# A change to a kernel

A Trainium2 kernel in Tile for eight cores. Each change is traced through the code before it is run; then its result is given, and at the end why.

## The inputs

From the reference program:

~~~python
D_MODEL = 1024
BATCH = 1
SEQ = 256
DEPTH = 1
HEAD_DIM = 64
NSA_HEADS = 8
NSA_KV_GROUPS = 2
NSA_REP = NSA_HEADS // NSA_KV_GROUPS
CMP_BLOCK = 32
CMP_STRIDE = 16
CMP_HIDDEN = 128
SLC_BLOCK = 64
SLC_TOP = 16
NSA_WINDOW = 512
NSA_QBLOCK = 64
FORCE_SCORE = 1.0e4
DIL_CONFIGS = ((128, 1), (512, 4), (2048, 16))
DIL_GROUPS = 3
DIL_HEADS_PER_GROUP = 4
DIL_HEADS = DIL_GROUPS * DIL_HEADS_PER_GROUP
DIL_QBLOCK = 128
D_FF = 2816
CONV_WIDTH = 3
RMS_EPS = 1e-6
NEG_INF = -1e30
D_IN = (NSA_HEADS * HEAD_DIM + 6 * NSA_KV_GROUPS * HEAD_DIM + 3 * NSA_HEADS
        + 3 * DIL_HEADS * HEAD_DIM + 2 * D_MODEL)
kernel_name = "hybrid_nsa_dilated_gated_merge"
_drawn_inputs = setup_float32
def setup_float32(seed: int = 0) -> dict:
    key = jax.random.key(0)
    ks = jax.random.split(key, 20)
    f = jnp.float32
    dh = HEAD_DIM
    def nrm(k, shape, scale):
        return jax.random.normal(k, shape, f) * scale
    return {
        "x": jax.random.normal(ks[0], (BATCH, SEQ, D_MODEL), f),
        "g_mix": 1.0 + nrm(ks[1], (DEPTH, D_MODEL), 0.01),
        "w_in": nrm(ks[2], (DEPTH, D_MODEL, D_IN), D_MODEL ** -0.5),
        "pe_cmp_k": nrm(ks[3], (DEPTH, CMP_BLOCK, dh), 0.1),
        "w_cmp_k1": nrm(ks[4], (DEPTH, CMP_BLOCK * dh, CMP_HIDDEN), (CMP_BLOCK * dh) ** -0.5),
        "w_cmp_k2": nrm(ks[5], (DEPTH, CMP_HIDDEN, dh), CMP_HIDDEN ** -0.5),
        "pe_cmp_v": nrm(ks[6], (DEPTH, CMP_BLOCK, dh), 0.1),
        "w_cmp_v1": nrm(ks[7], (DEPTH, CMP_BLOCK * dh, CMP_HIDDEN), (CMP_BLOCK * dh) ** -0.5),
        "w_cmp_v2": nrm(ks[8], (DEPTH, CMP_HIDDEN, dh), CMP_HIDDEN ** -0.5),
        "w_proj_nsa": nrm(ks[9], (DEPTH, NSA_HEADS * dh, D_MODEL), (NSA_HEADS * dh) ** -0.5),
        "w_proj_dil": nrm(ks[10], (DEPTH, DIL_HEADS_PER_GROUP * dh, D_MODEL), (DIL_HEADS_PER_GROUP * dh) ** -0.5),
        "w_out": nrm(ks[11], (DEPTH, D_MODEL, D_MODEL), D_MODEL ** -0.5),
        "g_ffn": 1.0 + nrm(ks[12], (DEPTH, D_MODEL), 0.01),
        "w_up": nrm(ks[13], (DEPTH, D_MODEL, 2 * D_FF), D_MODEL ** -0.5),
        "conv_w": nrm(ks[14], (DEPTH, CONV_WIDTH, D_FF), CONV_WIDTH ** -0.5),
        "conv_b": nrm(ks[15], (DEPTH, D_FF), 0.01),
        "w_down": nrm(ks[16], (DEPTH, D_FF, D_MODEL), D_FF ** -0.5),
        "g_final": 1.0 + nrm(ks[17], (D_MODEL,), 0.01),
    }
def setup_float32(seed=0):
    import zlib
    import numpy as np
    out = dict(_drawn_inputs(seed))
    spreads = {}
    factors = {'g_mix': 8.0,
     'pe_cmp_k': 8.0,
     'pe_cmp_v': 9.743,
     'g_ffn': 30.866,
     'conv_b': 41.613,
     'g_final': 33.064}
    for name, (base, spread) in spreads.items():
        noise = np.random.default_rng([zlib.crc32(name.encode()), seed]).standard_normal(out[name].shape)
        drawn = base * np.exp(spread * noise) if base else spread * noise
        out[name] = __import__('jax').numpy.asarray(drawn.astype(out[name].dtype))
    for name, factor in factors.items():
        out[name] = (out[name] * factor).astype(out[name].dtype)
    return out
def setup_inputs():
    return {k: jnp.asarray(v).astype(jnp.bfloat16) for k, v in setup_float32(0).items()}
~~~

## The kernel

This version passes the check below. Parts that the changes do not touch are left out, as marked.

~~~python
import ml_dtypes
import numpy as np
import concourse.bass as bass
from concourse import mybir
BF = mybir.dt.bfloat16
FH = mybir.dt.float16
F32 = mybir.dt.float32
ACTF = mybir.ActivationFunctionType
ALU = mybir.AluOpType
AX = mybir.AxisListType
GROUPS = [list(range(8))]
BIG = 1.0e30
EPS = 1e-6
DIL = ((128, 1), (512, 4), (2048, 16))
DBASE = 1304
def input_shard_spec():
    ax = ("core_a", "core_b", "hbm")
    return {
        "w_cmp_k1": (None, ax[1:], None),
        "w_cmp_v1": (None, ax[1:], None),
        "pe_cmp_k": (None, ax[1:], None),
        "pe_cmp_v": (None, ax[1:], None),
# ... lines 23 to 31 left out
def _tables():
# ... lines 33 to 36 left out
    md = np.zeros((2, 128, 3, 256))
# ... lines 38 to 48 left out
    tab = np.zeros((8, 128, 20), np.float32)
    dil_sl = (2.0 ** (-8.0 * np.arange(1, 13) / 12)).astype(np.float32).reshape(3, 4)
    for c in range(8):
        p = c // 2
        for i in range(2):
            tab[c, :, i] = -(2.0 ** -(2 * p + i + 1))
        for g in range(3):
            hi = np.float32(ml_dtypes.bfloat16(dil_sl[g, p]))
            tab[c, :, 2 + 2 * g] = -hi
            tab[c, :, 3 + 2 * g] = -np.float32(ml_dtypes.bfloat16(dil_sl[g, p] - hi))
        tab[c, :, 8:12] = cval
        for j in range(4):
            tab[c, 32 * j:32 * j + 32, 13 + 2 * (j % 2) + j // 2] = 0.5
# ... lines 62 to 64 left out
def kernel(tc, ins, outs):
    nc = tc.nc
    V, A, T, G, S = nc.vector, nc.scalar, nc.tensor, nc.gpsimd, nc.sync
# ... lines 68 to 73 left out
    idb_d = nc.inline_tensor(np.eye(128).astype(ml_dtypes.bfloat16), name="t_idb")
    idh_d = nc.inline_tensor(np.eye(128).astype(np.float16), name="t_idh")
    pid = S.partition_id()
    pp = pid // 2
    ss = pid % 2
    gg = pid // 4
# ... lines 80 to 86 left out
    with tc.sbuf_pool(name="sb", bufs=1) as sb, tc.psum_pool(name="ps", bufs=1) as psp:
        def st(name, shape, dt=BF):
            return sb.tile(shape, dt, name=name)
        def ps(shape, dt=F32, tag="ps", bufs=5):
            return psp.tile(shape, dt, name=tag, tag=tag, bufs=bufs)
        def ld(name, shape, src, dt=BF, eng=S):
            t = st(name, shape, dt)
            eng.dma_start(out=t[:], in_=src)
            return t
        xin = ins["x"][0].rearrange("(t p) d -> p t d", p=128)
        win = ins["w_in"][0].rearrange("(p k) c -> p k c", p=128)
        x_sb = st("x_sb", [128, 2, 1024])
        S.dma_start(out=x_sb[:, 0, :], in_=xin[:, 0, :])
        A.dma_start(out=x_sb[:, 1, :], in_=xin[:, 1, :])
        eps = st("eps", [128, 1], F32)
        V.memset(eps[:], EPS)
        dmy = st("dmy", [128, 8], F32)
        A.activation(dmy[:, 0:1], eps[:], ACTF.Exp)
        idh = ld("idh", [128, 128], idh_d[:, :], FH, A)
        gmix_b = ld("gmix_b", [128, 8], ins["g_mix"][0].rearrange("(p k) -> p k", p=128), BF, A)
        wcb = st("wcb", [128, 8, 2, 64])
        S.dma_start(out=wcb[:, :, 0, :], in_=win[:, :, bass.ds(512 + gg * 64, 64)])
        S.dma_start(out=wcb[:, :, 1, :], in_=win[:, :, bass.ds(640 + gg * 64, 64)])
        tab = ld("tab", [128, 20], tab_d[bass.ds(pid, 1), :, :].rearrange("o p c -> (o p) c"), F32)
# ... lines 111 to 124 left out
        md = st("md", [128, 3, 256])
        S.dma_start(out=md[:], in_=md_d[bass.ds(ss, 1), :, :, :].rearrange("o p g k -> (o p) g k"))
        w2 = {n: ld("w2" + n, [128, 64], ins[f"w_cmp_{n}2"][0]) for n in "kv"}
        mcmp = ld("mcmp", [128, 4, 32], mcmp_d[:, :, :])
        def after(dma, what):
            tc.add_manual_dep(dma.ins, what.ins.name, mybir.DependencyInfo(mybir.DependencyClass.Sync, mybir.DependencyReason.DATA),
                              reason="late load")
        wvg = st("wvg", [128, 8, 134])
        S.dma_start(out=wvg[:, :, 128:134], in_=win[:, :, bass.ds(1280 + pp * 6, 6)])
        wm = st("wm", [128, 8, 2, 128])
        cwr = st("cwr", [4, 352])
        wup = st("wup", [128, 8, 2, 352])
        wupi = ins["w_up"][0].rearrange("(k p) c -> p k c", p=128)
        def load_wup(h, j):
            return S.dma_start(out=wup[:, 2 * h:2 * h + 2, j, :], in_=wupi[:, 2 * h:2 * h + 2, bass.ds(2816 * j + pid * 352, 352)])
        def loads_mid(what):
            after(S.dma_start(out=wvg[:, :, 0:64], in_=win[:, :, bass.ds(896 + ss * 256 + gg * 64, 64)]), what)
            S.dma_start(out=wvg[:, :, 64:128], in_=win[:, :, bass.ds(DBASE + 2048 + pp * 64, 64)])
            for j in (1, 0):
                for h in range(2):
                    S.dma_start(out=wm[:, 4 * h:4 * h + 4, j, :], in_=win[:, 4 * h:4 * h + 4, bass.ds(3608 + 1024 * j + pid * 128, 128)])
            idb = ld("idb", [128, 128], idb_d[:, :])
            wdl = ld("wdl", [64, 4, 128], ins["w_proj_dil"][0].rearrange("(k p) c -> p k c", p=64))
            wna = ld("wna", [128, 4, 128], ins["w_proj_nsa"][0].rearrange("(k p) c -> p k c", p=128))
            gffn_b = ld("gffn_b", [128, 1], ins["g_ffn"][0].rearrange("(p o) -> p o", o=1))
            S.dma_start(out=cwr[0:3, :], in_=ins["conv_w"][0])
            S.dma_start(out=cwr[3:4, :], in_=ins["conv_b"][:, :])
            xs = ld("xs", [128, 2, 128], xin[:, :, bass.ds(pid * 128, 128)])
            wo = st("wo", [128, 8, 128])
            wo_src = ins["w_out"][0].rearrange("(k p) c -> p k c", p=128)
            for h in range(2):
                S.dma_start(out=wo[:, 4 * h:4 * h + 4, :], in_=wo_src[:, 4 * h:4 * h + 4, :])
            for j in range(2):
                load_wup(0, j)
            return idb, wdl, wna, gffn_b, xs, wo
        GC = st("GC", [128, 8, 30], F32)
        GD = st("GD", [64, 8, 256], FH)
        G1b = st("G1b", [64, 8, 128])
# ... lines 163 to 165 left out
        GS = st("GS", [128, 8, 2], F32)
        G4 = [st(f"G4_{i}", [128, 8, 256]) for i in range(2)] + [st(f"G4_{2 + t}", [96, 8, 128]) for t in range(2)]
        GF = [st(f"GF_{t}", [128, 8, 1], F32) for t in range(2)]
        G5 = [st(f"G5_{t}", [128, 8, 128]) for t in range(2)]
        every = [GC, GD, G1b, *G1, *G2, *G3, GS, *G4, *GF, *G5]
        with tc.collective(replica_groups=GROUPS, shared_outs=[e[:] for e in every], sems=len(every)) as cc:
            sems = iter(cc.sems)
            def gather(dst, payload):
                sem = next(sems)
                cc.remote_dma_broadcast_einops(dst[:], payload, remote_sem=sem, repeat="R p f -> S p R f")
                cc.wait_inc(sem, 16, acquire=[dst[:]])
            def a2a(dst, payload):
                sem = next(sems)
                cc.remote_dma_broadcast_einops(dst[:], payload, remote_sem=sem, rearrange="R P S F -> S P R F")
                cc.wait_inc(sem, 16, acquire=[dst[:]])
            def warm(n, src, w=256, tag="ps"):
                j = ps([128, 256], tag=tag, bufs=5 if tag == "ps" else 1)
                for _ in range(n):
                    T.matmul(j[:, 0:w], src[:, 0:128], src[:, 0:w], start=True, stop=True)
            E = mybir.EngineType
# ... lines 186 to 202 left out
            hdv = st("hdv", [128, 4, 32])
            ones = st("ones", [128, 128])
            onesh = st("onesh", [128, 128], FH)
            usb = st("usb", [128, 3, 258])
            z8 = st("z8", [128, 8], F32)
            junk_a = st("junk_a", [128, 2, 512])
            junk_v = st("junk_v", [128, 2, 512])
# ... lines 210 to 214 left out
            for t in range(2):
                A.activation(junk_a[:, t, :], x_sb[:, t, 0:512], ACTF.Square, scale=1.0 / 32, accum_out=sqa[:, t:t + 1])
                V.scalar_tensor_tensor(junk_v[:, t, :], x_sb[:, t, 512:1024], 1.0 / 1024, x_sb[:, t, 512:1024], ALU.mult, ALU.mult,
                                       accum_out=sqv[:, t:t + 1])
                V.scalar_tensor_tensor(sq[:, t:t + 1], sqv[:, t:t + 1], EPS, sqa[:, t:t + 1], ALU.add, ALU.add)
                G.tensor_tensor(rs1[:, t:t + 1], sq[:, t:t + 1], nhalf[:, 0:1], ALU.pow)
                if t == 0:
                    V.tensor_copy(gmix[:], gmix_b[:])
            for t in range(2):
                V.tensor_scalar(Drs[:, t, :], idh[:], rs1[:, t:t + 1], None, ALU.mult)
            G.memset(hdk[:], 0.0)
            G.memset(hdv[:], 0.0)
            G.memset(Vp[:], 0.0)
            G.memset(ones[:], 1.0 / 1024)
            G.memset(onesh[:], 1.0)
            G.memset(usb[:, :, 0:2], 0.0)
            G.memset(z8[:], 0.0)
            hT = st("hT", [128, 8, 256], FH)
            pt = [ps([128, 2, 256]) for _ in range(5)]
            where = ((0, 0), (0, 1), (1, 0), (1, 1), (2, 0), (2, 1), (3, 0), (4, 0))
            for t in range(2):
                for k in range(8):
                    T.matmul(pt[where[k][0]][:, where[k][1], t * 128:(t + 1) * 128], x_sb[:, t, k::8], Drs[:, t, :], start=True, stop=True, skip_group_check=True)
            for k in range(8):
                src = pt[where[k][0]][:, where[k][1], :]
                if k in (2, 3, 6):
                    A.activation(hT[:, k, :], src, ACTF.Copy, scale=gmix[:, k:k + 1])
                else:
                    V.tensor_scalar(hT[:, k, :], src, gmix[:, k:k + 1], None, ALU.mult)
            warm(8, wrm, tag="acc")
            pe_ps = ps([128, 8])
            T.matmul(pe_ps[:], pe_b[:], idh[0:8, 0:8], start=True, stop=True)
            pe = st("pe", [128, 8], F32)
            A.activation(pe[:], pe_ps[:], ACTF.Copy)
            def proj(out_ap, w_of_k):
                for n, k in enumerate((0, 2, 1, 3, 4, 6, 5, 7)):
                    T.matmul(out_ap, w_of_k(k), hT[:, k, :], start=(n == 0), stop=(n == 7))
            def projh(out_ap, w_of_k, t):
                for n, k in enumerate((0, 2, 1, 3, 4, 6, 5, 7)):
                    T.matmul(out_ap, w_of_k(k), hT[:, k, t * 128:(t + 1) * 128], start=(n == 0), stop=(n == 7))
            X = st("X", [128, 8, 15], FH)
            pc = ps([128, 272])
            proj(pc[:, 0:256], lambda k: wcb[:, k, :, :])
            dg = st("dg", [128, 8, 128])
            for i in range(2):
                V.tensor_scalar(dg[:, i, :], idh[:], tab[:, i:i + 1], None, ALU.mult)
            V.tensor_tensor(X[:], pc[:, bass.ds(coff_v, 240)].rearrange("p (b l) -> p l b", l=16)[:, 0:8, :],
                            pe[:].rearrange("p (l o) -> p l o", o=1).to_broadcast([128, 8, 15]), ALU.add)
            payc = st("payc", [128, 30], F32)
            payd = st("payd", [64, 2, 2, 2, 256], FH)
            def hidden():
                for kv in range(2):
                    r = slice(64 * kv, 64 * kv + 64)
                    ph = ps([128, 15])
                    for l in range(8):
                        T.matmul(ph[:], w1[r, l, :], X[r, l, :], start=(l == 0), stop=(l == 7))
                    if kv == 0:
                        A.activation(payc[:, 0:15], ph[:], ACTF.Copy)
                    else:
                        V.tensor_copy(payc[:, 15:30], ph[:])
                gather(GC, payc[:])
            def blk_mm(j):
                pb = [ps([128, 128]) for t in range(2)]
                for t in range(2):
                    projh(pb[t][:], lambda k: wblk[:, k, j * 128:(j + 1) * 128], t)
                return pb
            def blk_out(j, pb):
                last = None
                for hh in range(2):
                    r = slice(64 * hh, 64 * hh + 64)
                    s0, s1 = (pb[t][r, :].rearrange("p (o f) -> p o f", o=1).to_broadcast([64, 2, 128]) for t in range(2))
                    A.activation(payd[:, j, hh, :, 0:128], s0, ACTF.Copy, scale=tab[r, 12:13])
                    last = V.tensor_scalar(payd[:, j, hh, :, 128:256], s1, tab[r, 12:13], None, ALU.mult)
                return last
            pb = blk_mm(0)
            blk_out(0, pb)
            for i in range(2, 5):
                V.tensor_scalar(dg[:, i, :], idh[:], tab[:, i:i + 1], None, ALU.mult)
            hidden()
            pb = blk_mm(1)
            for i in range(5, 8):
                V.tensor_scalar(dg[:, i, :], idh[:], tab[:, i:i + 1], None, ALU.mult)
            gate = blk_out(1, pb)
            a2a(GD, payd[:].rearrange("p a b c f -> p (a b c) f"))
            idb, wdl, wna, gffn_b, xs, wo = loads_mid(gate)
            sps = [ps([128, 2, 128 * (t + 1)]) for t in range(2)]
            def bias(t):
                n = 128 * (t + 1)
                for i in range(2):
                    T.matmul(sps[t][:, i, :], dg[:, i, :], mc[:, 256 - n:256], start=(i == 0), stop=False, skip_group_check=True)
# ... lines 305 to 314 left out
            Q = [st(f"Q{t}", [64, 2, 128], FH) for t in range(2)]
            nm = [st(f"nm{t}", [128, 2], F32) for t in range(2)]
            P = [st(f"P{t}", [128, 2, 128 * (t + 1)], FH) for t in range(2)]
# ... lines 318 to 341 left out
                    A.activation(kcT[:], pkc[:], ACTF.Copy, scale=0.5)
            sd = ps([128, 3, 256], tag="sd", bufs=1)
            def dbias(g):
                T.matmul(sd[:, g, :], dg[:, 2 + 2 * g, :], md[:, g, :], start=(g != 1), stop=False, skip_group_check=True)
                T.matmul(sd[:, g, :], dg[:, 3 + 2 * g, :], md[:, g, :], start=False, stop=False, skip_group_check=True)
            dbias(0)
            sc = ps([128, 4, 32])
            for j in range(4):
# ... lines 350 to 364 left out
            A.activation(vc_s[:], pvc[:], ACTF.Copy)
            for g in range(3):
                T.matmul(sd[:, g, :], GD[:, g, bass.ds(ss_pe * 128, 128)], GD[:, 3 + g, :], start=False, stop=True, skip_group_check=True)
            pg = ps([128, 2, 6])
            for t in range(2):
                for k in range(8):
                    T.matmul(pg[:, t, :], hT[:, k, t * 128:(t + 1) * 128], wvg[:, k, 128:134], start=(k == 0), stop=(k == 7), skip_group_check=True)
            tg = st("tg", [128, 2, 6], F32)
            A.activation(tg[:], pg[:], ACTF.Tanh, scale=0.5)
            A.activation(sc_e[:], sc_s[:], ACTF.Exp)
            VC = st("VC", [128, 2, 2, 64])
# ... lines 376 to 379 left out
            G.tensor_scalar(gw[:], tg[:, :, bass.ds(1 + ss_g, 4)][:, :, 0:4:3], 1.0, 0.5, ALU.add, ALU.mult)
            G.tensor_scalar(gcm[:].rearrange("p i t -> p t i"), tg[:, :, 0:6:3], 1.0, None, ALU.add)
            G.tensor_tensor(gcm[:].rearrange("p i t -> p (i t)"), gcm[:].rearrange("p i t -> p (i t)"), tab[:, 8:12], ALU.mult)
            pvt = ps([128, 2, 2, 64], FH)
            for b in range(2):
                for g in range(2):
                    T.transpose(pvt[:, b, g, :], GD[:, 6 + g, b * 128:(b + 1) * 128], idh[0:64, 0:64])
            pvs = []
            for t in range(2):
                pv = ps([128, 128])
                pvs.append(pv)
                for k in range(8):
                    T.matmul(pv[:], hT[:, k, t * 128:(t + 1) * 128], wvg[:, k, 0:128], start=(k == 0), stop=(k == 7))
            nmd = st("nmd", [128, 1], F32)
            r = [st(f"r{t}", [128, 2], F32) for t in range(2)]
            V.reciprocal(r[0][:], l[0][:])
# ... lines 396 to 401 left out
            D = [st(f"D{t}", [128, 2, 128], FH) for t in range(2)]
            PT = [st(f"PT{t}", [128, 2, 128 * (t + 1)], FH) for t in range(2)]
            V.reciprocal(r[1][:], l[1][:])
            for t in range(2):
                for i in range(2):
                    V.tensor_scalar(D[t][:, i, :], idh[:], r[t][:, i:i + 1], gw[:, t, i:i + 1], ALU.mult, ALU.mult)
            lc = st("lc", [128, 4], F32)
            V.tensor_reduce(lc[:], sc_e[:], AX.X, ALU.add)
            V.reciprocal(lc[:], lc[:])
            V.reciprocal(ld_[:], ld_[:])
            Dd = st("Dd", [128, 128], FH)
            V.tensor_scalar(Dd[:], idh[:], ld_[:], None, ALU.mult)
            V.tensor_tensor(lc[:], lc[:], gcm[:].rearrange("p a b -> p (a b)"), ALU.mult)
            Pc = st("Pc", [128, 4, 32], FH)
            V.tensor_tensor(Pc[:], sc_e[:], lc[:].rearrange("p (a o) -> p a o", o=1).to_broadcast([128, 4, 32]), ALU.mult)
            sg = st("sg", [128, 2, 256], F32)
            def merge_mm(j):
                pz = ps([128, 256])
                proj(pz[:], lambda k: wm[:, k, j, :])
                return pz
            def merge_act(j, pz):
                A.activation(sg[:, j, :], pz[:], ACTF.Tanh, scale=0.5)
                G.tensor_scalar(sg[:, j, :], sg[:, j, :], 1.0, 0.5, ALU.add, ALU.mult)
            pps = {}
            def nsa_p(t):
                pps[t] = ps([128, 2, 128 * (t + 1)])
                for i in range(2):
                    for b in range(t + 1):
                        T.matmul(pps[t][:, i, b * 128:(b + 1) * 128], P[t][:, i, b * 128:(b + 1) * 128], D[t][:, i, :],
                                 start=True, stop=True, skip_group_check=True)
            O_ps = ps([128, 256], tag="acc", bufs=1)
            def nsa_pv(t, first=False):
                for i in range(2):
                    for b in range(t + 1):
                        T.matmul(O_ps[:, t * 128:(t + 1) * 128], Vp[:, b, 0, 64 - 64 * i:192 - 64 * i],
                                 PT[t][:, i, b * 128:(b + 1) * 128], start=(first and i == 0), stop=False, skip_group_check=True)
            nsa_p(0)
            nsa_p(1)
            ppd = ps([128, 3, 256], tag="sd", bufs=1)
            for g in range(3):
                for b in range(2):
                    T.matmul(ppd[:, g, b * 128:(b + 1) * 128], Pd[:, g, b * 128:(b + 1) * 128], Dd[:], start=True, stop=True,
                             skip_group_check=True)
            pz1 = merge_mm(1)
            A.activation(Vp[:, :, 1:3, 64:128], pvt[:], ACTF.Copy)
            A.activation(PT[0][:], pps[0][:], ACTF.Copy)
            A.activation(PT[1][:], pps[1][:], ACTF.Copy)
            ptc = ps([128, 128], FH)
            T.transpose(ptc[:], Pc[:].rearrange("p a b -> p (a b)"), idh[:])
            PTd = [st(f"PTd{g}", [128, 2, 128], FH) for g in range(3)]
            V.tensor_copy(PTd[0][:].rearrange("p a b -> p (a b)"), ppd[:, 0, :])
            A.activation(PTd[2][:].rearrange("p a b -> p (a b)"), ppd[:, 2, :], ACTF.Copy)
            V.tensor_copy(PTd[1][:].rearrange("p a b -> p (a b)"), ppd[:, 1, :])
            PTc = st("PTc", [128, 128], FH)
            V.tensor_copy(PTc[:], ptc[:])
            nsa_pv(0, True)
            nsa_pv(1)
            Od = ps([64, 128])
            for n, g in enumerate((0, 2, 1)):
                for b in range(2):
                    T.matmul(Od[:], Vp[:, b, 1 + g, 64:128], PTd[g][:, b, :], start=(n == 0 and b == 0), stop=(n == 2 and b == 1))
            pay1b = st("pay1b", [64, 128])
# ... lines 464 to 466 left out
                T.matmul(O_ps[:, t * 128:(t + 1) * 128], VC[:, t, :, :], PTc[:], start=False, stop=False, skip_group_check=True)
            pay1 = st("pay1", [128, 256])
            gate = V.tensor_copy(pay1[:], O_ps[:])
            for t in range(2):
                gather(G1[t], pay1[:, t * 128:(t + 1) * 128])
            merge_act(1, pz1)
            pz0 = merge_mm(0)
            merge_act(0, pz0)
            A.activation(dmy[:, 2:3], sg[:, 0, 0:1], ACTF.Gelu_apprx_tanh)
# ... lines 476 to 480 left out
            V.tensor_copy(cw[:, 0:2, :], pcw[:, 0:2, :])
            V.tensor_copy(cw[0:96, 2, :], pcw[0:96, 2, :])
            cdg = st("cdg", [128, 9, 128])
            for j in range(9):
                np_ = 128 if j < 6 else 96
                V.tensor_scalar(cdg[0:np_, j, :], idb[0:np_, :], cw[0:np_, j // 3, j % 3:j % 3 + 1], None, ALU.mult)
            warm(8, pay1)
            for h in range(1, 4):
                for j in range(2):
                    after(load_wup(h, j), gate)
            gffn = st("gffn", [128, 1], F32)
            G.tensor_copy(gffn[:], gffn_b[:])
            mb = st("mb", [128, 256], F32)
# ... lines 494 to 501 left out
            for t in range(2):
                h = slice(t * 128, t * 128 + 128)
                ya = ps([128, 128])
                for R in range(8):
                    T.matmul(ya[:], wna[:, R // 2, :], G1[t][:, R, :], start=(R == 0), stop=(R == 7))
                V.tensor_tensor(ma[:, h], ya[:], sg[:, 0, h], ALU.mult)
                V.tensor_tensor(mixed[t][:], ma[:, h], mb[:, h], ALU.add)
                gather(G2[t], mixed[t][:])
            x1p = [ps([128, 128]) for t in range(2)]
            for t in range(2):
                T.matmul(x1p[t][:], xs[:, t, :], idb[:], start=True, stop=False, skip_group_check=True)
            warm(14, mixed[0], 128)
# ... lines 514 to 546 left out
            Rb = st("Rb", [128, 256], F32)
            def wsl(i, k, j):
                if i < 2:
                    return wup[:, k, j, 0:256].rearrange("p (c two) -> p two c", two=2)[:, i, :]
                return wup[:, k, j, 256:352]
            M = (128, 128, 96)
            up, gp, cp = {}, {}, {}
            def mm3(o, i, j, ts=(0, 1)):
                for t in ts:
                    for k in range(8):
                        T.matmul(o[:M[i], t * 128:(t + 1) * 128], wsl(i, k, j), G3[t][:, k, :],
                                 start=(t == ts[0] and k == 0), stop=(t == ts[-1] and k == 7), skip_group_check=True)
            def do_u(i):
                V.tensor_tensor(usb[:M[i], i, 2:258], up[i][:M[i], :], Rb[:M[i], :], ALU.mult)
            def do_conv(i):
                cp[i] = ps([128, 256])
                m = M[i]
                for j in range(3):
                    T.matmul(cp[i][:m, :], cdg[:m, 3 * i + j, :m], usb[:m, i, j:j + 256], start=(j == 0), stop=(j == 2))
            ge = [st(f"ge{i}", [128, 256], F32) for i in range(3)]
            gr = [st(f"gr{i}", [128, 256], F32) for i in range(3)]
            act = [st(f"act{i}", [128, 256]) for i in range(3)]
            def do_gr(i, h=slice(0, 256)):
                V.tensor_tensor(gr[i][:M[i], h], gp[i][:M[i], h], Rb[:M[i], h], ALU.mult)
            def do_act(i, h=slice(0, 256)):
                m = M[i]
                A.activation(ge[i][:m, h], cp[i][:m, h], ACTF.Gelu_apprx_tanh, bias=cw[:m, i, 3:4])
                V.tensor_tensor(act[i][:m, h], gr[i][:m, h], ge[i][:m, h], ALU.mult)
            for i in range(3):
                up[i] = ps([128, 256])
                mm3(up[i], i, 0)
                if i == 0:
                    for t in range(2):
                        T.matmul(rb_ps[:, t * 128:(t + 1) * 128], onesh[:], D2[:, t, :], start=True, stop=True)
                    V.tensor_copy(Rb[:], rb_ps[:])
                do_u(i)
                if i > 0:
                    do_conv(i - 1)
                    do_act(i - 1)
                    gather(G4[i - 1], act[i - 1][:])
                gp[i] = ps([128, 256])
                if i < 2:
                    mm3(gp[i], i, 1)
                    do_gr(i)
                else:
                    gpt = [gp[i], ps([128, 256])]
                    for t in range(2):
                        h = slice(t * 128, t * 128 + 128)
                        mm3(gpt[t], i, 1, (t,))
                        if t == 0:
                            do_conv(i)
                        gp[i] = gpt[t]
                        do_gr(i, h)
                        do_act(i, h)
                        gather(G4[2 + t], act[i][:96, h])
            y = [ps([128, 128], tag="acc", bufs=1), ps([128, 128])]
            mm = []
            for t in range(2):
# ... lines 605 to 616 left out
            pay5 = st("pay5", [128, 2, 128])
            fin = st("fin", [128, 2, 1024])
            sf = st("sf", [128, 4], F32)
            j8 = st("j8", [128, 2, 8], F32)
            for t in range(2):
                A.activation(j5[:, t, :], y[t][:], ACTF.Square, scale=1.0 / 32, accum_out=pf[:, t:t + 1])
                V.tensor_tensor(pay5[:, t, :], y[t][:], gf[:], ALU.mult)
                gather(GF[t], pf[:, t:t + 1])
                gather(G5[t], pay5[:, t, :])
            for t in range(2):
                V.scalar_tensor_tensor(j8[:, t, :], GF[t][:, :, 0], EPS / 8, z8[:], ALU.add, ALU.add, accum_out=sf[:, 2 * t:2 * t + 1])
                G.tensor_tensor(sf[:, 2 * t + 1:2 * t + 2], sf[:, 2 * t:2 * t + 1], nhalf[:, 0:1], ALU.pow)
                V.tensor_scalar(fin[:, t, :].rearrange("p (r c) -> p r c", r=8), G5[t][:], sf[:, 2 * t + 1:2 * t + 2], None, ALU.mult)
                (S if t == 0 else A).dma_start(out=out[0, t * 128:(t + 1) * 128, :], in_=fin[:, t, :])
            ms.__exit__(None, None, None)
~~~

## The check

Each version is built for the chip and then run in the instruction-level simulator with its race detector on. The run must end, and the outputs must be finite and agree with the reference within bounds. A version can fail by a data race, a semaphore race, a deadlock, NaN or inf, wrong values, a read of memory that it has not written, or a refusal by the build. The simulator fills memory that was never written with NaN and refuses most reads of bytes that still belong to an earlier tile. Tile gives a tile its slot at its first write; tiles of one tag take their slots in the order in which the code first writes them, while other ready work may be reordered; a deadlock over slots is found when the kernel is built.

## Change 1, to the kernel above

~~~diff
--- before.py
+++ after.py
@@ -53,9 +53,7 @@
         for i in range(2):
             tab[c, :, i] = -(2.0 ** -(2 * p + i + 1))
         for g in range(3):
-            hi = np.float32(ml_dtypes.bfloat16(dil_sl[g, p]))
-            tab[c, :, 2 + 2 * g] = -hi
-            tab[c, :, 3 + 2 * g] = -np.float32(ml_dtypes.bfloat16(dil_sl[g, p] - hi))
+            tab[c, :, 2 + g] = -dil_sl[g, p]
         tab[c, :, 8:12] = cval
         for j in range(4):
             tab[c, 32 * j:32 * j + 32, 13 + 2 * (j % 2) + j // 2] = 0.5
@@ -138,25 +136,34 @@
         def load_wup(h, j):
             return S.dma_start(out=wup[:, 2 * h:2 * h + 2, j, :], in_=wupi[:, 2 * h:2 * h + 2, bass.ds(2816 * j + pid * 352, 352)])
         def loads_mid(what):
-            after(S.dma_start(out=wvg[:, :, 0:64], in_=win[:, :, bass.ds(896 + ss * 256 + gg * 64, 64)]), what)
-            S.dma_start(out=wvg[:, :, 64:128], in_=win[:, :, bass.ds(DBASE + 2048 + pp * 64, 64)])
+            late = []
+            def lda(t, src):
+                late.append(S.dma_start(out=t, in_=src))
+            lda(wvg[:, :, 0:64], win[:, :, bass.ds(896 + ss * 256 + gg * 64, 64)])
+            lda(wvg[:, :, 64:128], win[:, :, bass.ds(DBASE + 2048 + pp * 64, 64)])
             for j in (1, 0):
                 for h in range(2):
-                    S.dma_start(out=wm[:, 4 * h:4 * h + 4, j, :], in_=win[:, 4 * h:4 * h + 4, bass.ds(3608 + 1024 * j + pid * 128, 128)])
-            idb = ld("idb", [128, 128], idb_d[:, :])
-            wdl = ld("wdl", [64, 4, 128], ins["w_proj_dil"][0].rearrange("(k p) c -> p k c", p=64))
-            wna = ld("wna", [128, 4, 128], ins["w_proj_nsa"][0].rearrange("(k p) c -> p k c", p=128))
-            gffn_b = ld("gffn_b", [128, 1], ins["g_ffn"][0].rearrange("(p o) -> p o", o=1))
-            S.dma_start(out=cwr[0:3, :], in_=ins["conv_w"][0])
-            S.dma_start(out=cwr[3:4, :], in_=ins["conv_b"][:, :])
-            xs = ld("xs", [128, 2, 128], xin[:, :, bass.ds(pid * 128, 128)])
-            wo = st("wo", [128, 8, 128])
-            wo_src = ins["w_out"][0].rearrange("(k p) c -> p k c", p=128)
+                    lda(wm[:, 4 * h:4 * h + 4, j, :], win[:, 4 * h:4 * h + 4, bass.ds(3608 + 1024 * j + pid * 128, 128)])
+            idb = st("idb", [128, 128])
+            wdl = st("wdl", [64, 4, 128])
+            wna = st("wna", [128, 4, 128])
+            gffn_b = st("gffn_b", [128, 1])
+            lda(idb[:], idb_d[:, :])
+            lda(gffn_b[:], ins["g_ffn"][0].rearrange("(p o) -> p o", o=1))
+            lda(cwr[0:3, :], ins["conv_w"][0])
+            lda(cwr[3:4, :], ins["conv_b"][:, :])
+            lda(wdl[:], ins["w_proj_dil"][0].rearrange("(k p) c -> p k c", p=64))
+            lda(wna[:], ins["w_proj_nsa"][0].rearrange("(k p) c -> p k c", p=128))
+            for d in late:
+                after(d, what)
+            return idb, wdl, wna, gffn_b
+        xs = st("xs", [128, 2, 128])
+        wo = st("wo", [128, 8, 128])
+        wo_src = ins["w_out"][0].rearrange("(k p) c -> p k c", p=128)
+        def loads_late(what):
+            after(S.dma_start(out=xs[:], in_=xin[:, :, bass.ds(pid * 128, 128)]), what)
             for h in range(2):
-                S.dma_start(out=wo[:, 4 * h:4 * h + 4, :], in_=wo_src[:, 4 * h:4 * h + 4, :])
-            for j in range(2):
-                load_wup(0, j)
-            return idb, wdl, wna, gffn_b, xs, wo
+                after(S.dma_start(out=wo[:, 4 * h:4 * h + 4, :], in_=wo_src[:, 4 * h:4 * h + 4, :]), what)
         GC = st("GC", [128, 8, 30], F32)
         GD = st("GD", [64, 8, 256], FH)
         G1b = st("G1b", [64, 8, 128])
@@ -203,6 +210,7 @@
             hdv = st("hdv", [128, 4, 32])
             ones = st("ones", [128, 128])
             onesh = st("onesh", [128, 128], FH)
+            dg = st("dg", [128, 5, 128], FH)
             usb = st("usb", [128, 3, 258])
             z8 = st("z8", [128, 8], F32)
             junk_a = st("junk_a", [128, 2, 512])
@@ -218,46 +226,47 @@
                                        accum_out=sqv[:, t:t + 1])
                 V.scalar_tensor_tensor(sq[:, t:t + 1], sqv[:, t:t + 1], EPS, sqa[:, t:t + 1], ALU.add, ALU.add)
                 G.tensor_tensor(rs1[:, t:t + 1], sq[:, t:t + 1], nhalf[:, 0:1], ALU.pow)
+            V.tensor_copy(gmix[:], gmix_b[:])
+            for t in range(2):
+                V.tensor_scalar(Drs[:, t, :], idh[:], rs1[:, t:t + 1], None, ALU.mult)
+            hT = [st(f"hT{t}", [128, 8, 128], FH) for t in range(2)]
+            for t in range(2):
                 if t == 0:
-                    V.tensor_copy(gmix[:], gmix_b[:])
-            for t in range(2):
-                V.tensor_scalar(Drs[:, t, :], idh[:], rs1[:, t:t + 1], None, ALU.mult)
+                    pt = [ps([128, 5, 128], tag="sd", bufs=1), ps([128, 3, 128])]
+                    pk_ = [pt[0][:, k, :] for k in range(5)] + [pt[1][:, k, :] for k in range(3)]
+                    dv = [(0, 5, pt[0])]
+                else:
+                    pt = [ps([128, 4, 128]), ps([128, 3, 128]), ps([128, 1, 128], tag="acc", bufs=1)]
+                    pk_ = [pt[0][:, k, :] for k in range(4)] + [pt[2][:, 0, :]] + [pt[1][:, k, :] for k in range(3)]
+                    dv = [(0, 4, pt[0]), (4, 5, pt[2])]
+                for k in (5, 0, 1, 6, 2, 3, 7, 4):
+                    T.matmul(pk_[k], x_sb[:, t, k::8], Drs[:, t, :], start=True, stop=True, skip_group_check=True)
+                for a, b, src in dv:
+                    V.tensor_tensor(hT[t][:, a:b, :], src[:], gmix[:, a:b].rearrange("p (k o) -> p k o", o=1).to_broadcast([128, b - a, 128]), ALU.mult)
+                for k in range(5, 8):
+                    A.activation(hT[t][:, k, :], pt[1][:, k - 5, :], ACTF.Copy, scale=gmix[:, k:k + 1])
+            for i in range(5):
+                G.tensor_scalar(dg[:, i, :], idh[:], tab[:, i:i + 1], None, ALU.mult)
             G.memset(hdk[:], 0.0)
             G.memset(hdv[:], 0.0)
-            G.memset(Vp[:], 0.0)
-            G.memset(ones[:], 1.0 / 1024)
-            G.memset(onesh[:], 1.0)
+            G.memset(z8[:], 0.0)
             G.memset(usb[:, :, 0:2], 0.0)
-            G.memset(z8[:], 0.0)
-            hT = st("hT", [128, 8, 256], FH)
-            pt = [ps([128, 2, 256]) for _ in range(5)]
-            where = ((0, 0), (0, 1), (1, 0), (1, 1), (2, 0), (2, 1), (3, 0), (4, 0))
-            for t in range(2):
-                for k in range(8):
-                    T.matmul(pt[where[k][0]][:, where[k][1], t * 128:(t + 1) * 128], x_sb[:, t, k::8], Drs[:, t, :], start=True, stop=True, skip_group_check=True)
-            for k in range(8):
-                src = pt[where[k][0]][:, where[k][1], :]
-                if k in (2, 3, 6):
-                    A.activation(hT[:, k, :], src, ACTF.Copy, scale=gmix[:, k:k + 1])
-                else:
-                    V.tensor_scalar(hT[:, k, :], src, gmix[:, k:k + 1], None, ALU.mult)
-            warm(8, wrm, tag="acc")
+            warm(3, wrm, tag="acc")
             pe_ps = ps([128, 8])
             T.matmul(pe_ps[:], pe_b[:], idh[0:8, 0:8], start=True, stop=True)
             pe = st("pe", [128, 8], F32)
             A.activation(pe[:], pe_ps[:], ACTF.Copy)
             def proj(out_ap, w_of_k):
-                for n, k in enumerate((0, 2, 1, 3, 4, 6, 5, 7)):
-                    T.matmul(out_ap, w_of_k(k), hT[:, k, :], start=(n == 0), stop=(n == 7))
+                for t in range(2):
+                    for k in range(8):
+                        T.matmul(out_ap[:, t * 128:(t + 1) * 128], w_of_k(k), hT[t][:, k, :], start=(t == 0 and k == 0),
+                                 stop=(t == 1 and k == 7), skip_group_check=True)
             def projh(out_ap, w_of_k, t):
-                for n, k in enumerate((0, 2, 1, 3, 4, 6, 5, 7)):
-                    T.matmul(out_ap, w_of_k(k), hT[:, k, t * 128:(t + 1) * 128], start=(n == 0), stop=(n == 7))
+                for k in range(8):
+                    T.matmul(out_ap, w_of_k(k), hT[t][:, k, :], start=(k == 0), stop=(k == 7))
             X = st("X", [128, 8, 15], FH)
             pc = ps([128, 272])
             proj(pc[:, 0:256], lambda k: wcb[:, k, :, :])
-            dg = st("dg", [128, 8, 128])
-            for i in range(2):
-                V.tensor_scalar(dg[:, i, :], idh[:], tab[:, i:i + 1], None, ALU.mult)
             V.tensor_tensor(X[:], pc[:, bass.ds(coff_v, 240)].rearrange("p (b l) -> p l b", l=16)[:, 0:8, :],
                             pe[:].rearrange("p (l o) -> p l o", o=1).to_broadcast([128, 8, 15]), ALU.add)
             payc = st("payc", [128, 30], F32)
@@ -288,15 +297,14 @@
                 return last
             pb = blk_mm(0)
             blk_out(0, pb)
-            for i in range(2, 5):
-                V.tensor_scalar(dg[:, i, :], idh[:], tab[:, i:i + 1], None, ALU.mult)
             hidden()
             pb = blk_mm(1)
-            for i in range(5, 8):
-                V.tensor_scalar(dg[:, i, :], idh[:], tab[:, i:i + 1], None, ALU.mult)
             gate = blk_out(1, pb)
             a2a(GD, payd[:].rearrange("p a b c f -> p (a b c) f"))
-            idb, wdl, wna, gffn_b, xs, wo = loads_mid(gate)
+            idb, wdl, wna, gffn_b = loads_mid(gate)
+            G.memset(Vp[:], 0.0)
+            G.memset(ones[:], 1.0 / 1024)
+            G.memset(onesh[:], 1.0)
             sps = [ps([128, 2, 128 * (t + 1)]) for t in range(2)]
             def bias(t):
                 n = 128 * (t + 1)
@@ -342,8 +350,7 @@
                     A.activation(kcT[:], pkc[:], ACTF.Copy, scale=0.5)
             sd = ps([128, 3, 256], tag="sd", bufs=1)
             def dbias(g):
-                T.matmul(sd[:, g, :], dg[:, 2 + 2 * g, :], md[:, g, :], start=(g != 1), stop=False, skip_group_check=True)
-                T.matmul(sd[:, g, :], dg[:, 3 + 2 * g, :], md[:, g, :], start=False, stop=False, skip_group_check=True)
+                T.matmul(sd[:, g, :], dg[:, 2 + g, :], md[:, g, :], start=(g != 1), stop=False, skip_group_check=True)
             dbias(0)
             sc = ps([128, 4, 32])
             for j in range(4):
@@ -368,7 +375,7 @@
             pg = ps([128, 2, 6])
             for t in range(2):
                 for k in range(8):
-                    T.matmul(pg[:, t, :], hT[:, k, t * 128:(t + 1) * 128], wvg[:, k, 128:134], start=(k == 0), stop=(k == 7), skip_group_check=True)
+                    T.matmul(pg[:, t, :], hT[t][:, k, :], wvg[:, k, 128:134], start=(k == 0), stop=(k == 7), skip_group_check=True)
             tg = st("tg", [128, 2, 6], F32)
             A.activation(tg[:], pg[:], ACTF.Tanh, scale=0.5)
             A.activation(sc_e[:], sc_s[:], ACTF.Exp)
@@ -384,12 +391,13 @@
             for b in range(2):
                 for g in range(2):
                     T.transpose(pvt[:, b, g, :], GD[:, 6 + g, b * 128:(b + 1) * 128], idh[0:64, 0:64])
+            G.tensor_copy(Vp[:, :, 1:3, 64:128], pvt[:])
             pvs = []
             for t in range(2):
                 pv = ps([128, 128])
                 pvs.append(pv)
                 for k in range(8):
-                    T.matmul(pv[:], hT[:, k, t * 128:(t + 1) * 128], wvg[:, k, 0:128], start=(k == 0), stop=(k == 7))
+                    T.matmul(pv[:], hT[t][:, k, :], wvg[:, k, 0:128], start=(k == 0), stop=(k == 7))
             nmd = st("nmd", [128, 1], F32)
             r = [st(f"r{t}", [128, 2], F32) for t in range(2)]
             V.reciprocal(r[0][:], l[0][:])
@@ -405,12 +413,12 @@
             for t in range(2):
                 for i in range(2):
                     V.tensor_scalar(D[t][:, i, :], idh[:], r[t][:, i:i + 1], gw[:, t, i:i + 1], ALU.mult, ALU.mult)
+            V.reciprocal(ld_[:], ld_[:])
+            Dd = st("Dd", [128, 128], FH)
+            V.tensor_scalar(Dd[:], idh[:], ld_[:], None, ALU.mult)
             lc = st("lc", [128, 4], F32)
             V.tensor_reduce(lc[:], sc_e[:], AX.X, ALU.add)
             V.reciprocal(lc[:], lc[:])
-            V.reciprocal(ld_[:], ld_[:])
-            Dd = st("Dd", [128, 128], FH)
-            V.tensor_scalar(Dd[:], idh[:], ld_[:], None, ALU.mult)
             V.tensor_tensor(lc[:], lc[:], gcm[:].rearrange("p a b -> p (a b)"), ALU.mult)
             Pc = st("Pc", [128, 4, 32], FH)
             V.tensor_tensor(Pc[:], sc_e[:], lc[:].rearrange("p (a o) -> p a o", o=1).to_broadcast([128, 4, 32]), ALU.mult)
@@ -437,27 +445,25 @@
                                  PT[t][:, i, b * 128:(b + 1) * 128], start=(first and i == 0), stop=False, skip_group_check=True)
             nsa_p(0)
             nsa_p(1)
-            ppd = ps([128, 3, 256], tag="sd", bufs=1)
+            ppd = [ps([128, 2, 256]), ps([128, 1, 256])]
             for g in range(3):
                 for b in range(2):
-                    T.matmul(ppd[:, g, b * 128:(b + 1) * 128], Pd[:, g, b * 128:(b + 1) * 128], Dd[:], start=True, stop=True,
+                    T.matmul(ppd[g // 2][:, g % 2, b * 128:(b + 1) * 128], Pd[:, g, b * 128:(b + 1) * 128], Dd[:], start=True, stop=True,
                              skip_group_check=True)
-            pz1 = merge_mm(1)
-            A.activation(Vp[:, :, 1:3, 64:128], pvt[:], ACTF.Copy)
             A.activation(PT[0][:], pps[0][:], ACTF.Copy)
             A.activation(PT[1][:], pps[1][:], ACTF.Copy)
             ptc = ps([128, 128], FH)
             T.transpose(ptc[:], Pc[:].rearrange("p a b -> p (a b)"), idh[:])
             PTd = [st(f"PTd{g}", [128, 2, 128], FH) for g in range(3)]
-            V.tensor_copy(PTd[0][:].rearrange("p a b -> p (a b)"), ppd[:, 0, :])
-            A.activation(PTd[2][:].rearrange("p a b -> p (a b)"), ppd[:, 2, :], ACTF.Copy)
-            V.tensor_copy(PTd[1][:].rearrange("p a b -> p (a b)"), ppd[:, 1, :])
+            for g in range(2):
+                V.tensor_copy(PTd[g][:].rearrange("p a b -> p (a b)"), ppd[0][:, g, :])
+            A.activation(PTd[2][:].rearrange("p a b -> p (a b)"), ppd[1][:, 0, :], ACTF.Copy)
             PTc = st("PTc", [128, 128], FH)
             V.tensor_copy(PTc[:], ptc[:])
             nsa_pv(0, True)
             nsa_pv(1)
             Od = ps([64, 128])
-            for n, g in enumerate((0, 2, 1)):
+            for n, g in enumerate((0, 1, 2)):
                 for b in range(2):
                     T.matmul(Od[:], Vp[:, b, 1 + g, 64:128], PTd[g][:, b, :], start=(n == 0 and b == 0), stop=(n == 2 and b == 1))
             pay1b = st("pay1b", [64, 128])
@@ -467,8 +473,10 @@
                 T.matmul(O_ps[:, t * 128:(t + 1) * 128], VC[:, t, :, :], PTc[:], start=False, stop=False, skip_group_check=True)
             pay1 = st("pay1", [128, 256])
             gate = V.tensor_copy(pay1[:], O_ps[:])
+            loads_late(gate)
             for t in range(2):
                 gather(G1[t], pay1[:, t * 128:(t + 1) * 128])
+            pz1 = merge_mm(1)
             merge_act(1, pz1)
             pz0 = merge_mm(0)
             merge_act(0, pz0)
@@ -481,13 +489,11 @@
             V.tensor_copy(cw[:, 0:2, :], pcw[:, 0:2, :])
             V.tensor_copy(cw[0:96, 2, :], pcw[0:96, 2, :])
             cdg = st("cdg", [128, 9, 128])
-            for j in range(9):
-                np_ = 128 if j < 6 else 96
-                V.tensor_scalar(cdg[0:np_, j, :], idb[0:np_, :], cw[0:np_, j // 3, j % 3:j % 3 + 1], None, ALU.mult)
-            warm(8, pay1)
-            for h in range(1, 4):
-                for j in range(2):
-                    after(load_wup(h, j), gate)
+            for j in range(6, 9):
+                V.tensor_scalar(cdg[0:96, j, :], idb[0:96, :], cw[0:96, 2, j % 3:j % 3 + 1], None, ALU.mult)
+            warm(4, pay1)
+            for h in range(2):
+                after(load_wup(h, 0), gate)
             gffn = st("gffn", [128, 1], F32)
             G.tensor_copy(gffn[:], gffn_b[:])
             mb = st("mb", [128, 256], F32)
@@ -505,8 +511,10 @@
                 for R in range(8):
                     T.matmul(ya[:], wna[:, R // 2, :], G1[t][:, R, :], start=(R == 0), stop=(R == 7))
                 V.tensor_tensor(ma[:, h], ya[:], sg[:, 0, h], ALU.mult)
-                V.tensor_tensor(mixed[t][:], ma[:, h], mb[:, h], ALU.add)
+                gate2 = V.tensor_tensor(mixed[t][:], ma[:, h], mb[:, h], ALU.add)
                 gather(G2[t], mixed[t][:])
+            for h, j in ((2, 0), (3, 0), (0, 1), (1, 1), (2, 1), (3, 1)):
+                after(load_wup(h, j), gate2)
             x1p = [ps([128, 128]) for t in range(2)]
             for t in range(2):
                 T.matmul(x1p[t][:], xs[:, t, :], idb[:], start=True, stop=False, skip_group_check=True)
@@ -551,11 +559,11 @@
                 return wup[:, k, j, 256:352]
             M = (128, 128, 96)
             up, gp, cp = {}, {}, {}
-            def mm3(o, i, j, ts=(0, 1)):
+            def mm3(o, i, j, ts=(0, 1), own=False):
                 for t in ts:
                     for k in range(8):
                         T.matmul(o[:M[i], t * 128:(t + 1) * 128], wsl(i, k, j), G3[t][:, k, :],
-                                 start=(t == ts[0] and k == 0), stop=(t == ts[-1] and k == 7), skip_group_check=True)
+                                 start=((own or t == 0) and k == 0), stop=((own or t == 1) and k == 7), skip_group_check=True)
             def do_u(i):
                 V.tensor_tensor(usb[:M[i], i, 2:258], up[i][:M[i], :], Rb[:M[i], :], ALU.mult)
             def do_conv(i):
@@ -572,33 +580,48 @@
                 m = M[i]
                 A.activation(ge[i][:m, h], cp[i][:m, h], ACTF.Gelu_apprx_tanh, bias=cw[:m, i, 3:4])
                 V.tensor_tensor(act[i][:m, h], gr[i][:m, h], ge[i][:m, h], ALU.mult)
-            for i in range(3):
+            cv = [st(f"cv{i}", [128, 256], F32) for i in range(2)]
+            def conv_v(i):
+                A.activation(cv[i][:], usb[:, i, 0:256], ACTF.Identity, bias=cw[:, i, 3:4], scale=cw[:, i, 0:1])
+                for j in (1, 2):
+                    V.scalar_tensor_tensor(cv[i][:], usb[:, i, j:j + 256], cw[:, i, j:j + 1], cv[i][:], ALU.mult, ALU.add)
+                A.activation(ge[i][:], cv[i][:], ACTF.Gelu_apprx_tanh)
+            def act_v(i):
+                do_gr(i)
+                V.tensor_tensor(act[i][:], gr[i][:], ge[i][:], ALU.mult)
+                gather(G4[i], act[i][:])
+            for i in range(2):
                 up[i] = ps([128, 256])
-                mm3(up[i], i, 0)
+                gp[i] = ps([128, 256])
                 if i == 0:
+                    mm3(up[0], 0, 0, (0,))
+                    mm3(gp[0], 0, 1, (0,))
+                    mm3(up[0], 0, 0, (1,))
                     for t in range(2):
                         T.matmul(rb_ps[:, t * 128:(t + 1) * 128], onesh[:], D2[:, t, :], start=True, stop=True)
                     V.tensor_copy(Rb[:], rb_ps[:])
+                    mm3(gp[0], 0, 1, (1,))
+                else:
+                    mm3(up[1], 1, 0)
+                    mm3(gp[1], 1, 1)
                 do_u(i)
-                if i > 0:
-                    do_conv(i - 1)
-                    do_act(i - 1)
-                    gather(G4[i - 1], act[i - 1][:])
-                gp[i] = ps([128, 256])
-                if i < 2:
-                    mm3(gp[i], i, 1)
-                    do_gr(i)
-                else:
-                    gpt = [gp[i], ps([128, 256])]
-                    for t in range(2):
-                        h = slice(t * 128, t * 128 + 128)
-                        mm3(gpt[t], i, 1, (t,))
-                        if t == 0:
-                            do_conv(i)
-                        gp[i] = gpt[t]
-                        do_gr(i, h)
-                        do_act(i, h)
-                        gather(G4[2 + t], act[i][:96, h])
+                conv_v(i)
+                act_v(i)
+            i = 2
+            up[i] = ps([128, 256])
+            mm3(up[i], i, 0)
+            do_u(i)
+            gpt = [ps([128, 256]) for t in range(2)]
+            for t in range(2):
+                h = slice(t * 128, t * 128 + 128)
+                mm3(gpt[t], i, 1, (t,), own=True)
+                if t == 0:
+                    do_conv(i)
+                gp[i] = gpt[t]
+                do_gr(i, h)
+                do_act(i, h)
+                gather(G4[2 + t], act[i][:96, h])
+            A.activation(dmy[0:96, 4:5], ge[2][0:96, 255:256], ACTF.Sqrt, scale=0.0, bias=eps[0:96, :])
             y = [ps([128, 128], tag="acc", bufs=1), ps([128, 128])]
             mm = []
             for t in range(2):
@@ -617,6 +640,7 @@
             pay5 = st("pay5", [128, 2, 128])
             fin = st("fin", [128, 2, 1024])
             sf = st("sf", [128, 4], F32)
+            sr = st("sr", [128, 2], F32)
             j8 = st("j8", [128, 2, 8], F32)
             for t in range(2):
                 A.activation(j5[:, t, :], y[t][:], ACTF.Square, scale=1.0 / 32, accum_out=pf[:, t:t + 1])
@@ -625,7 +649,12 @@
                 gather(G5[t], pay5[:, t, :])
             for t in range(2):
                 V.scalar_tensor_tensor(j8[:, t, :], GF[t][:, :, 0], EPS / 8, z8[:], ALU.add, ALU.add, accum_out=sf[:, 2 * t:2 * t + 1])
-                G.tensor_tensor(sf[:, 2 * t + 1:2 * t + 2], sf[:, 2 * t:2 * t + 1], nhalf[:, 0:1], ALU.pow)
-                V.tensor_scalar(fin[:, t, :].rearrange("p (r c) -> p r c", r=8), G5[t][:], sf[:, 2 * t + 1:2 * t + 2], None, ALU.mult)
+                A.activation(sf[:, 2 * t + 1:2 * t + 2], sf[:, 2 * t:2 * t + 1], ACTF.Sqrt)
+                if t == 0:
+                    V.reciprocal(sr[:, 0:1], sf[:, 1:2])
+            for t in range(2):
+                if t == 1:
+                    V.reciprocal(sr[:, 1:2], sf[:, 3:4])
+                V.tensor_scalar(fin[:, t, :].rearrange("p (r c) -> p r c", r=8), G5[t][:], sr[:, t:t + 1], None, ALU.mult)
                 (S if t == 0 else A).dma_start(out=out[0, t * 128:(t + 1) * 128, :], in_=fin[:, t, :])
             ms.__exit__(None, None, None)
~~~

### Trace

1. The diff, hunk by hunk.
- `_tables`: the dilated slope becomes one value in `tab` columns 2 to 4, where hi and lo parts filled 2 to 7.
- Loads: `loads_mid` gates every DMA on `gate`; `xs` and `wo` move to `loads_late`; `wup` is split over `gate` and `gate2`.
- `dg` becomes fp16 `[128, 5, 128]`, written by `G`. `hT` becomes two tiles. `pt` uses tags `sd`, `ps` and `acc`.
- Memsets of `Vp`, `ones`, `onesh` move after `a2a(GD, ...)`.
- `dbias` issues one matmul instead of two.
- `G.tensor_copy(Vp[:, :, 1:3, 64:128], pvt[:])` replaces an `A.activation` copy.
- `Dd` moves before `lc`; `ppd` becomes two `ps` tiles; `pz1` moves after the `G1` gathers.
- `cdg` is written only for j 6 to 8; convolutions 0 and 1 go to `conv_v`.
- The u/g loop is rewritten, with `own` in `mm3`. The tail takes `Sqrt` and `V.reciprocal`.

2. Slope table. Is some column read that is no longer written with a slope? `dg[:, i, :]` takes `tab[:, i:i + 1]` for i = 0 to 4: columns 0 and 1 are NSA, 2 to 4 dilated. `dbias(g)` reads `dg[:, 2 + g, :]`, so 2, 3, 4. Other columns keep their places (8 to 12, 13 up). Precision: one fp16 rounding is about 2^-11 relative, where bf16 hi plus lo carried about 16 bits. `md` entries are partly left out, so the size of the bias error cannot be formed, but large distances come with small weights. This is a small doubt.

3. Late loads. `after(d, what)` names the DMA and `gate`, which is traced before `loads_mid(gate)`. `gate` there is the last `V.tensor_scalar` of `blk_out(1, pb)`, which needs `pb` and `tab` and none of the late loads. No cycle. In `loads_late(gate)` the gate is the `pay1` copy, which depends on `O_ps`; `xs` is first read at `x1p` and `wo` is not printed before that. `wup` pieces: (0,0),(1,0) after `gate`; (2,0),(3,0) and four j = 1 pieces after `gate2`. All eight pairs of h and j are covered, so no part of `wup` is left unwritten.

4. PSUM for `hT`. `pt[0]` for t = 0 is `[128, 5, 128]` fp32 = 2560 bytes, so two banks; `sd` elsewhere is 3 x 256 x 4 = 3072 bytes, also two. Each slice is 512 bytes: k = 3 ends at byte 2048, k = 4 starts there, so none crosses a bank. Banks: `ps` 5, `sd` 2, `acc` 1, total 8. Each matmul has `start=True` and a single write, so clearing bits in a shared bank does not disturb data of completed neighbours. t = 1 takes k 0 to 3 in `pt[0]`, k 4 in `acc`, k 5 to 7 in `pt[1]`. The multiply `V.tensor_tensor` has one PSUM input and `gmix` in SBUF, which is legal. `hT[t]` gets 0 to 4 from V and 5 to 7 from A, so all eight are written.

5. `proj`. With t = 0, k = 0 `start=True` clears the bits of the whole bank; t = 1 columns then have clear bits, so the first write there overwrites and later ones add. Correct, provided both halves sit in one bank: `pc` is 272 x 4 = 1088 bytes, `pz` 1024. Both do.

6. `dg` on the Pool engine: `G.tensor_scalar(dg[:, i, :], idh[:], tab[:, i:i + 1], ...)` has both inputs in SBUF and an SBUF output. Legal.

7. `dbias`. g = 0 and g = 2 start, g = 1 does not. Bank 0 holds g 0 and 1 (bytes 0 to 2047), bank 1 holds g 2. g = 1 finds cleared bits after g = 0's start, then overwrites. The later `stop=True` matmuls add. The flags hold with one matmul instead of two.

8. The new copy: `G.tensor_copy(Vp[:, :, 1:3, 64:128], pvt[:])`. Is each operand legal for its engine? The name `G` is bound by `V, A, T, G, S = nc.vector, nc.scalar, nc.tensor, nc.gpsimd, nc.sync`. `Vp` is written by `G.memset(Vp[:], 0.0)` and used as stationary operand, so SBUF. The source is `pvt = ps([128, 2, 2, 64], FH)`, and `ps` returns `psp.tile(...)` from `tc.psum_pool(name="ps", bufs=1)`. It is filled by `T.transpose(pvt[:, b, g, :], ...)`, and TensorE writes only to PSUM. So the Pool engine is given a PSUM read operand. The Trainium skill's page "PSUM — Partial Sum Buffer" says that GpSimd has no PSUM port and that any GpSimd op with a PSUM operand fails the back end's verifier. The engine is named outright, not chosen through an engine-agnostic call, so nothing reroutes it. The instruction is emitted unconditionally. Its other printed Pool neighbours, such as `G.tensor_scalar(gw[:], tg[...])` and `G.tensor_tensor(gcm...)`, take SBUF tiles `tg`, `gcm`, `tab`; this is the only added Pool access to PSUM. The question ends in a fault at the build.

9. `ppd`. `ppd[g // 2][:, g % 2, ...]`: g = 0, 1 in tile 0 (2048 bytes, one bank), g = 2 in tile 1 plane 0. `PTd` reads match. `ps` order around it: `pvt`, `pv0`, `pv1`, `pps0`, `pps1`, then `ppd0` needs the slot of `pvt`, released after the copy of step 8, traced earlier. `ppd1` needs `pv0`, whose readers are partly left out. No printed cycle.

10. `cdg`: `do_conv(2)` reads j = 6 to 8 and rows below 96, all written. `conv_v(i)` uses tap j with `usb[:, i, j:j + 256]` and `cw[:, i, j]`, bias column 3 in the Identity: the same three taps. `usb` columns 0:2 are memset, the rest written by `do_u`.

11. `mm3` for i = 0: ts = (0,) starts at t = 0; ts = (1,) starts nothing and finds clear bits in columns 128 to 255. For i = 2, `own=True` restarts in separate `gpt` tiles, each read only in its half. Correct.

12. Tail: `sf` column 2t goes through Sqrt to 2t + 1; `sr` is its reciprocal. The EPS sum is 8 x EPS/8. Square scale 1/32 gives the mean. `sr[:, 1:2]` is written before the t = 1 multiply. Legal and finite.

13. Weighing. The table rounding of step 2 is a slight doubt that would matter only in a run. Step 8 is certain on every schedule and is met before any simulation: a GpSimd instruction with a PSUM source. The forecast is that the build refuses the kernel on `G.tensor_copy(Vp[:, :, 1:3, 64:128], pvt[:])`.

Verdict before the run: the build refuses it (chance of passing: 3 in 100).

### Result

The version was refused by the build.

~~~text
ValueError: I-525 (InstTensorCopy): ins[0], tensor 'ps_520', is in PSUM, which the Pool engine (nc.gpsimd) cannot read or write, and the compiler refuses it. Issue this instruction on nc.vector or nc.scalar, or give it a tensor in SBUF
~~~

## Trying a fix

Step 8 already found this fault: `ps_520` is `pvt`, the fp16 tile from `ps`, and ins[0] of I-525 is the source of `G.tensor_copy(Vp[:, :, 1:3, 64:128], pvt[:])`. The repair must give this copy to an engine that reaches PSUM; no other printed Pool instruction has a PSUM operand.

~~~diff
--- before.py
+++ after.py
@@ -392,5 +392,5 @@
                 for g in range(2):
                     T.transpose(pvt[:, b, g, :], GD[:, 6 + g, b * 128:(b + 1) * 128], idh[0:64, 0:64])
-            G.tensor_copy(Vp[:, :, 1:3, 64:128], pvt[:])
+            A.activation(Vp[:, :, 1:3, 64:128], pvt[:], ACTF.Copy)
             pvs = []
             for t in range(2):
~~~

ScalarE reads fp16 from PSUM, and the kernel before the change used this same instruction, so the refusal should go. At its early place the copy needs only the transposes and the memset of `Vp`, so it can free the slot of `pvt` before `ppd` asks for one, and no slot is added. What remains is a second fault hidden by the first: slots around `rb_ps` in left-out lines, or the fp16 slopes. Neither looks likely. Chance of passing: 86 in 100.

The patched version passed the check.

The run confirms that ScalarE may take `pvt` from PSUM and that neither the slots nor the fp16 slopes, the two risks named in the forecast, fail the check; the patched version was not run on a chip. The patch cures the fault for the check. It gives up only the placement of this copy on Pool, keeps its early position and the rest of the change, and adds no wait by hand. The forecast's "must" is too strict: the message also allows the copy to stay on Pool if its source is a tensor in SBUF, which would take a first copy out of PSUM on Vector or Scalar.

## Why change 1 failed

The rule that decides the case is that GpSimd has no PSUM access and an operand there is refused. The build's message states it, and so does the Trainium skill's page "PSUM — Partial Sum Buffer". Before the change, the same copy was `A.activation(Vp[:, :, 1:3, 64:128], pvt[:], ACTF.Copy)` on ScalarE, which may read PSUM; that protected it.

On a chip. The build refuses this version, so no program exists and nothing reaches a chip.

The trace in hindsight. Step 8 decided it, by the binding of `G` and the pool of `pvt`. Two steps need correcting. Step 3 says "`wo` is not printed before that"; `wo` is declared by `wo = st("wo", [128, 8, 128])` and written in `loads_late`, both printed before `x1p`. What holds is that no printed line reads it before `x1p`. Step 9 says of `pv0` "whose readers are partly left out": no line that reads `pvs` is printed at all. Its slot order recounts correctly over the printed lines, but some lines between the `pv` loop and `nsa_p` are left out, so it rests on a guess. Step 2 left the slope rounding open because `md` is partly left out. The patched version keeps that rounding and the slot order of the change, so its pass settles both doubts for the simulator.

To carry over. When a change gives an instruction, such as the copy `A.activation(..., pvt[:], ACTF.Copy)`, to another engine, check which memory each of its operands lives in: a tile from the PSUM pool cannot be an operand of an `nc.gpsimd` instruction, neither as source nor as destination.
